# A change to a kernel

A Trainium2 kernel in raw Bass. Each change is traced through the code before it is run; then its result is given, and at the end why.

## The inputs

From the reference program:

~~~python
D_MODEL = 1024
BATCH = 1
SEQ = 2048
DEPTH = 1
F32 = jnp.float32
EPS = 1e-6
N_MEM = 256
D_MIX = D_MODEL
D_A = D_MIX // 4
D_B = D_MIX // 4
D_C = D_MIX // 4
D_D = D_MIX - D_A - D_B - D_C
HG_HEADS = 4
HG_DK = D_A // HG_HEADS
HG_DV = D_A // HG_HEADS
HG_CHUNK = 64
LRU_BLOCKS = 4
LRU_BW = D_B // LRU_BLOCKS
LRU_CONV = 4
LRU_C = 8.0
S5_GROUP = 16
S5_GROUPS = D_C // S5_GROUP
S5_STATE = 64
RW_HEADS = 4
RW_HD = D_D // RW_HEADS
RW_DECAY_LORA = 32
RW_A_LORA = 32
RW_G_LORA = 64
RW_LN_EPS = 64e-5
P_D = 3 * D_D + RW_DECAY_LORA + RW_A_LORA + RW_G_LORA
XA_HEADS = 4
XA_HD = D_MODEL // XA_HEADS
D_FF = 2816
FFN_CONV = 3
IN_SIZES = (D_A, D_A, D_A, D_A, D_B, D_B, D_C, P_D)
P_IN = sum(IN_SIZES)
IN_SPLITS = tuple(int(v) for v in np.cumsum(IN_SIZES)[:-1])
RW_SPLITS = tuple(int(v) for v in np.cumsum((D_D, D_D, D_D, RW_DECAY_LORA, RW_A_LORA, RW_G_LORA))[:-1])
kernel_name = 'hymba_style_hgrn2_rglru_s5_rwkv7_hybrid'
~~~

The reference program's inputs, by name, type and shape:

~~~text
x: float32 [1, 2048, 1024]
mem: float32 [1, 256, 1024]
lb_param: float32 [1, 256]
mix_norm: float32 [1, 1024]
w_in: float32 [1, 1024, 2688]
w_out: float32 [1, 1024, 1024]
hg_norm: float32 [1, 256]
lru_conv_w: float32 [1, 4, 256]
lru_conv_b: float32 [1, 256]
lru_wa: float32 [1, 4, 64, 64]
lru_ba: float32 [1, 4, 64]
lru_wx: float32 [1, 4, 64, 64]
lru_bx: float32 [1, 4, 64]
lru_lam: float32 [1, 4, 64]
lru_norm: float32 [1, 256]
s5_a_re: float32 [1, 16, 64]
s5_a_im: float32 [1, 16, 64]
s5_log_dt: float32 [1, 16]
s5_b_re: float32 [1, 16, 64, 16]
s5_b_im: float32 [1, 16, 64, 16]
s5_c_re: float32 [1, 16, 16, 64]
s5_c_im: float32 [1, 16, 16, 64]
s5_d: float32 [1, 256]
s5_w_glu: float32 [1, 256, 256]
s5_b_glu: float32 [1, 256]
s5_norm: float32 [1, 256]
rw_mu: float32 [1, 896]
rw_w0: float32 [1, 256]
rw_w_up: float32 [1, 32, 256]
rw_a0: float32 [1, 256]
rw_a_up: float32 [1, 32, 256]
rw_g_up: float32 [1, 64, 256]
rw_k_k: float32 [1, 256]
rw_k_a: float32 [1, 256]
rw_r_k: float32 [1, 4, 64]
rw_ln_g: float32 [1, 256]
rw_ln_b: float32 [1, 256]
xa_norm: float32 [1, 1024]
xa_mem_norm: float32 [1, 1024]
xa_wq: float32 [1, 1024, 1024]
xa_wkv: float32 [1, 1024, 2048]
xa_wo: float32 [1, 1024, 1024]
ffn_norm: float32 [1, 1024]
ffn_w_up: float32 [1, 1024, 5632]
ffn_conv_w: float32 [1, 3, 5632]
ffn_conv_b: float32 [1, 5632]
ffn_w_down: float32 [1, 2816, 1024]
final_norm: float32 [1024]
~~~

## The kernel

This version passes the check below. Parts that the changes do not touch are left out, as marked.

~~~python
from contextlib import ExitStack
import concourse.bass as bass
import numpy as np
from concourse import mybir
F32 = mybir.dt.float32
F32R = mybir.dt.float32r
I32 = mybir.dt.int32
ALU = mybir.AluOpType
ACT = mybir.ActivationFunctionType
AX_X = mybir.AxisListType.X
P = 128
SEQ, D_MODEL, N_MEM = 2048, 1024, 256
KT = D_MODEL // P
G2 = 2
TB = 512
NB = SEQ // TB
TC = 128
# ... lines 18 to 23 left out
HD = 64
# ... lines 25 to 36 left out
class Signal:
    def __init__(self, sem, n=1, unit=1, seed=0):
        self.sem, self.n, self.unit, self.seed = sem, n, unit, seed
    def at(self, p, k=None, back=0):
        k = self.n if k is None else k + 1
        return self.sem, p * (self.n * self.unit) + ((self.seed - back) * self.n + k) * self.unit
    def seed_by(self, engine):
        engine.sem_inc(self.sem, self.seed * self.n * self.unit)
class Own:
    def __init__(self, engine, sem, p=0, n=0):
        self.engine, self.sem, self.p, self.n, self.k = engine, sem, p, n, 0
    def done(self, instruction, signal=None, k=0):
        if signal is None:
            instruction.then_inc(self.sem, 1)
            self.k += 1
            self.engine.wait_ge(self.sem, self.p * self.n + self.k)
        else:
            instruction.then_inc(signal.sem, 1)
            self.engine.wait_ge(*signal.at(self.p, k))
    def check(self):
        assert self.k == self.n, f"{self.k} instructions of its own in a pass, {self.n} were said"
def load_constants(nc, ctx, mixers, D):
    def sb(name, shape, dt=F32):
        return ctx.enter_context(nc.sbuf_tensor(name, shape, dt))
# ... lines 61 to 69 left out
    C = {"prm": prm, "ident": cst[:, 0:P], "headones": cst[:, P:2 * P], "ones": cst[:, 2 * P:3 * P], "reset": cst[:, 3 * P:],
# ... lines 71 to 114 left out
def project_and_prepare(nc, ctx, D, C):
    with ExitStack() as mem:
        def sb(name, shape, dt=F32):
            return mem.enter_context(nc.sbuf_tensor(name, shape, dt))
        def bank(name, shape):
            return mem.enter_context(nc.psum_tensor(name, shape, F32))
        def sig(name, n=1, unit=1, seed=0):
            return Signal(nc.alloc_semaphore(name), n, unit, seed)
# ... lines 123 to 126 left out
        hn = [sb(f"hn_{n}", [P, KT, TB], F32R) for n in ("high", "low")]
# ... lines 128 to 176 left out
        def _(sp):
# ... lines 178 to 196 left out
            def run(p, has_next, has_before=True):
                if has_before:
                    sp.wait_ge(*dve_end.at(p - 1))
                    sp.sem_inc(s1_hold, 1)
                    left = list(results(p - 1))
                if has_next:
                    sp.wait_ge(*turned.at(p))
                    sp.sem_inc(s1_hold, 1)
                    load_x(p + 1)
                for n in range(WR, NF + (WR if has_next else 0)):
# ... lines 207 to 210 left out
                    if n == 9:
                        sp.wait_ge(*z_mixed.at(p, 4))
                        sp.sem_inc(s1_hold, 1)
# ... lines 214 to 229 left out
        def _(pool):
            def run(p, has_next):
                for n in range(NF):
                    pool.wait_ge(*w_high_ready.at(p, n))
                    pool.tensor_tensor(w_low[:, n % WR], w_ring[:, n % WR], w_high[:, n % WR], ALU.subtract).then_inc(w_split.sem, 1)
            blocks(nc.gpsimd.Fori, run)
        @block.tensor
        def _(pe):
# ... lines 238 to 248 left out
            def run(p, has_next):
                def for_act(m, lhs, rhs):
                    pe.wait_ge(*(aux_out.at(p, m - 2) if m >= 2 else aux_out.at(p, m + NA - 2, back=1)))
                    pe.matmul(aux_a[:, m % 2], lhs, rhs, start=True, stop=True).then_inc(aux_done.sem, 1)
                def dve_bank_free(m):
                    pe.wait_ge(*(vaux_out.at(p, m - 1) if m else vaux_out.at(p, back=1)))
# ... lines 255 to 285 left out
                for n in range(NF):
                    pe.wait_ge(*(proj_out.at(p, n - 3) if n >= 3 else proj_out.at(p, NF - 3 + n, back=1)))
# ... lines 288 to 310 left out
        def _(act):
# ... lines 312 to 314 left out
            def squares(p):
                own = Own(act, norm_act, p, CB - 1)
# ... lines 317 to 321 left out
            def high(p, n):
                act.wait_ge(*w_in[n % WR].at(p, n // WR))
                act.activation(w_high[:, n % WR], w_ring[:, n % WR], ACT.Copy).then_inc(w_high_ready.sem, 1)
# ... lines 325 to 328 left out
            def run(p, has_next):
                own = Own(act, act_own, p, ACT_OWN)
                act.wait_ge(*dve_end.at(p, back=1))
                act.wait_ge(*vaux_done.at(p, back=1))
                def take(n, dst, func=ACT.Copy):
# ... lines 334 to 340 left out
                for n in range(Z_TILES):
                    if n == 3:
                        act.wait_ge(*r_stored.at(p, back=1))
# ... lines 344 to 352 left out
                act.wait_ge(*stored.at(p, back=1))
                for t in range(G2):
                    take_small(4 + t, T["dg"][:, t], ACT.Copy)
# ... lines 356 to 376 left out
                for t in range(G2):
                    act.activation(T["k"][:, t], T["k"][:, t], ACT.Copy, scale=C["one_minus_lb"][:, t:t + 1])
# ... lines 379 to 399 left out
                for m in range(2 * G2):
# ... lines 401 to 410 left out
                    own.done(act.activation(tok[:, :, m * P:(m + 1) * P], aux_a[:, m % 2].rearrange("p (j n) -> p j n", j=CB),
                                            ACT.Copy), aux_out, 10 + m)
# ... lines 413 to 421 left out
        def _(dve):
# ... lines 423 to 425 left out
            start = Own(dve, sig("s1_dve_start").sem)
# ... lines 427 to 432 left out
            def scale_block(p):
                own = Own(dve, norm_dve, p, 1)
# ... lines 435 to 439 left out
            def gained(p):
                own = Own(dve, gain_dve, p, KT)
                for k in range(KT):
                    dve.wait_ge(*turned.at(p, k))
                    own.done(dve.tensor_scalar(hn[0][:, k], turn[:, k % 2], col("mix_norm", k), None, ALU.mult))
                    dve.scalar_tensor_tensor(hn[1][:, k], turn[:, k % 2], col("mix_norm", k), hn[0][:, k], ALU.mult,
                                             ALU.subtract).then_inc(hn_ready.sem, 1)
            def run(p, has_next):
                own = Own(dve, dve_own, p, 60)
                for n in range(Z_TILES):
                    if n == 3:
                        dve.wait_ge(*r_stored.at(p, back=1))
                    dve.wait_ge(*proj_out.at(p, n))
                    own.done(dve.tensor_copy(z_last[:], z[:, n, TB:]))
                    own.done(dve.tensor_tensor(dz[:], z[:, n, 0:TB], z[:, n, 1:], ALU.subtract))
# ... lines 455 to 467 left out
                dve.wait_ge(*stored.at(p, back=1))
# ... lines 469 to 499 left out
                for t in range(G2):
                    own.done(dve.scalar_tensor_tensor(T["e"][:, t], T["f"][:, t], 0.0, T["e"][:, t], ALU.min, ALU.subtract))
# ... lines 502 to 542 left out
def scan_chunks(nc, ctx, D, C):
    with ExitStack() as mem:
        def sb(name, shape, dt=F32):
            return mem.enter_context(nc.sbuf_tensor(name, shape, dt))
        def bank(name, shape):
            return mem.enter_context(nc.psum_tensor(name, shape, F32))
        def sig(name, n=1, unit=1, seed=0):
            return Signal(nc.alloc_semaphore(name), n, unit, seed)
        H = G2 * 2
        NL = len(LEVELS)
        NI = NL - 2
# ... lines 554 to 565 left out
        small = [sb(f"small{u}", [P, 6, G2]) for u in range(2)]
        grow = sb("grow", [P, G2])
        scores_d = [sb(f"scores_d{u}", [P, 3, H, TC]) for u in range(2)]
# ... lines 569 to 575 stand in the diff
        w = sb("w", [P, 2, G2, HD])
        corner_y = sb("corner_y", [P, H, HD])
        inv = [sb(f"inv{u}", [P, H, TC]) for u in range(2)]
        bk_tok = [sb(f"bk_tok{u}", [P, 2, G2, TC]) for u in range(2)]
        kc_tok = [sb(f"kc_tok{u}", [P, G2, TC]) for u in range(2)]
        rhs = sb("rhs", [P, H, HD])
        sa = sb("sa", [P, H, HD])
# ... lines 583 to 587 left out
        ps_t = bank("ps_t", [P, 2, TB])
        ps_k = bank("ps_k", [P, 2, TB])
        ps_g = bank("ps_g", [P, 2, TB])
        ps_q = bank("ps_q", [P, 2, TB])
        ident, level_mask, pair_mask = C["ident"], C["level_mask"], C["pair_mask"]
        eye = level_mask[:, NI + 1:NI + 2]
        Q, K, CUM, R, KP, KK, B = range(len(SCAN) - 1)
        BR, KPK, KPR = range(3)
# ... lines 596 to 600 left out
        t_done, low_out, corner_out = sig("t_done"), sig("low_out"), sig("corner_out")
        first_inv, off_ready = sig("first_inv"), sig("off_ready", NI)
        kinds_done, kinds_out = sig("kinds_done", 2), sig("kinds_out", 3)
# ... lines 604 to 607 left out
        turned_k, tok_out = sig("turned_k"), sig("tok_out", 1, 1, 1)
        pairs_a, scored_a, raw_used = sig("pairs_a", 2), sig("scored_a", 2), sig("raw_used")
        diag_out = sig("diag_out", 1, 1, 1)
        rhs_done, rhs_ready, sa_done, sa_ready, ds_done = (sig(n) for n in (
# ... lines 612 to 618 stand in the diff
            return slice(q * HD, (q + 1) * HD)
        def slot(q, t):
            return q * G2 + t
        def head(q, t):
            return slice((t * 2 + q) * HD, (t * 2 + q + 1) * HD)
        def heads(mask, n):
            return mask.broadcast_to([P, H, n])
# ... lines 626 to 630 left out
        def _(sp):
# ... lines 632 to 639 left out
                at = bass.ds(p, 1)
                for dst, src in ((va[u][:], D["va"][at]), (vd[u][:], D["vd"][at])):
                    sp.dma_start(dst, src.rearrange("a p b -> (a p) b")).then_inc(v_loaded[u].sem, 16)
# ... lines 643 to 657 stand in the diff
            iterations(run)
            for s in stored:
                sp.wait_ge(*s.at(NCH // 2 - 1))
        @block.gpsimd
        def _(pool):
# ... lines 663 to 666 left out
            def prepare(p, k, u):
                pool.wait_ge(*loaded[u].at(k))
                q, kk, cum = feats[u][:, Q], feats[u][:, K], feats[u][:, CUM]
                for part in PARTS:
                    for m in part:
                        b = LEVELS[m]
                        (c0, c1), (x0, x1) = sides(cum, b), sides(halves[u][:, m], b)
                        middle = c0[:, :, :, b - 1:b].broadcast_to([P, G2, TC // (2 * b), b])
                        pool.tensor_tensor(x0, middle, c0, ALU.subtract)
                        last = pool.tensor_tensor(x1, c1, middle, ALU.subtract)
# ... lines 677 to 685 left out
            def run(i, k, u, steps, has_b):
                if steps > 0:
                    n = i + 1
                    pool.wait_ge(*low_out.at(n))
                    pool.wait_ge(*inv_out.at(n - 1)) if has_b else None
                    for m in range(NI):
                        pool.tensor_tensor(off[:, m], low[:], heads(level_mask[:, m + 1:m + 2], HD), ALU.mult).then_inc(off_ready.sem, 1)
                if steps > 1:
# ... lines 694 to 700 left out
        def _(act):
            act.wait_ge(C["prepared"], 1)
            for s in (cx_out, tok_out, oy_out, diag_out):
# ... lines 704 to 716 left out
                    act.activation(kc[u][:, t], cum[:, t], ACT.Exp, bias=cum[:, t, TC - 1:TC], scale=-1.0)
                act.activation(small[u][:, 5], cum[:, :, TC - 1], ACT.Exp).then_inc(exp_qk.sem, 1)
            def exp_halves(p, u, n):
# ... lines 720 to 733 stand in the diff
                                   scale=-1.0).then_inc(rhs_ready.sem, 1)
                if has_a:
                    for g in range(2):
                        act.wait_ge(*x0_done.at(n, g))
                        act.activation(invs[:, g, 0].rearrange("p t n -> p (t n)"), ps_g[:, g, P:2 * P], ACT.Copy).then_inc(x0_out.sem, 1)
                if has_b:
                    act.wait_ge(*sa_done.at(i))
                    act.activation(sa[:].rearrange("p h n -> p (h n)"), ps_t[:, 1, 0:H * HD], ACT.Copy).then_inc(sa_ready.sem, 1)
                for level in range(NI - 1):
                    if has_a:
                        for g in range(2):
                            act.wait_ge(*x_done.at(n, 2 * level + g))
                            act.activation(invs[:, g].rearrange("p a t n -> p (a t n)"), ps_g[:, g, P:3 * P], ACT.Copy).then_inc(x_out.sem, 1)
                    if level == 0 and has_prep:
                        exp_halves(i + 2, u, 0)
                    if level == 1 and has_b:
                        act.wait_ge(*out_done.at(i))
                        act.wait_ge(*stored[u].at(k, back=1))
                        act.activation(oy[u][:].rearrange("p k t n -> p (k t n)"), ps_t[:, 0], ACT.Copy).then_inc(oy_out.sem, 1)
                    if level == 2 and has_prep:
# ... lines 754 to 756 left out
                    if level == 3 and has_prep:
                        prepare_a(i + 2, u)
                if has_a:
                    for g in range(2):
                        act.wait_ge(*x_done.at(n, 2 * (NI - 1) + g))
                    act.activation(invs[0:HD, :, 0].rearrange("p g t n -> p g (t n)"), ps_g[0:HD, :, P:2 * P], ACT.Copy)
                    for j in range(2):
# ... lines 764 to 769 stand in the diff
                    act.wait_ge(*cx_done.at(n))
                    act.activation(inv[v][0:HD, :, HD:].rearrange("p (g t) n -> p g t n", g=2),
                                   ps_g[0:HD, :, P:2 * P].rearrange("p g (t n) -> p g t n", t=G2), ACT.Copy, scale=-1.0).then_inc(cx_out.sem, 1)
                    act.wait_ge(*scored_a.at(n, 1))
                    for j in range(2):
                        last = act.activation(scores_a[v][rows(j), :, rows(j)], diag_a[rows(j)], ACT.Copy)
                    last.then_inc(diag_out.sem, 1)
            act.wait_ge(*loaded[0].at(0))
            prepare_d(0, 0)
# ... lines 779 to 784 stand in the diff
            start = Own(dve, own["start"])
            dve.wait_ge(C["prepared"], 1)
            zeros = [x[u][:] for u in range(2) for x in (state_a, state_d, scores_a, scores_d, inv)]
            for x in (*zeros, diag_a[:], cs[0][:, :, 0:1], cs[1][:, :, 0:1]):
                last = dve.memset(x, 0.0)
            start.done(last)
            dve.wait_ge(C["loaded"], C["loaded_n"])
# ... lines 792 to 798 stand in the diff
                dve.tensor_scalar(s[:, 0], mid, -DECAY, None, ALU.mult)
                dve.tensor_scalar(s[:, 1], mid, DECAY, None, ALU.mult)
                dve.tensor_tensor(s[:, 2], cs[u][:, :, TC], mid, ALU.subtract).then_inc(mids.sem, 1)
            def prepare_kr(p, u):
# ... lines 803 to 813 left out
            def state_steps(i, u):
                me = Own(dve, own["dve_b"], i, 2)
                dve.tensor_tensor(grow[:], small[u][:, 4], small[1 - u][:, 3], ALU.mult)
                me.done(dve.tensor_tensor(grown_a[:], state_a[u][:], small[u][:, 5].rearrange("p (t n) -> p t n", n=1).broadcast_to([P, G2, HD]),
                                          ALU.mult))
                dve.wait_ge(*ds_done.at(i))
                b = ps_t[:, 1]
                me.done(dve.tensor_tensor(grown_d[:], b[:, 2 * P:3 * P].rearrange("p (t n) -> p t n", t=G2), state_d[u][:], ALU.add))
                dve.tensor_tensor(state_a[1 - u][:], b[:, 3 * P:].rearrange("p (t n) -> p t n", t=G2), grown_a[:], ALU.add)
                dve.tensor_tensor(state_d[1 - u][:], grown_d[:], grow[:].rearrange("p (t n) -> p t n", n=1).broadcast_to([P, G2, HD]),
                                  ALU.mult).then_inc(states.sem, 1)
                me.check()
            def kind(v, c, at):
                m = 0 if c == KPK else 1
                mask = pair_mask[:, m:m + 1].bitcast(I32).rearrange("p a (b n) -> p a b n", b=1).broadcast_to([P, 2, G2, TC])
                dve.copy_predicated(scores_d[v][:, c].rearrange("p (q t) n -> p q t n", q=2), mask,
                                    ps_k[:, :, at:at + G2 * TC].rearrange("p q (t n) -> p q t n", t=G2)).then_inc(kinds_out.sem, 1)
            def pick(me, m, at):
                mask = level_mask[:, m:m + 1].bitcast(I32).rearrange("p a (b n) -> p a b n", b=1).broadcast_to([P, 2, G2, HD])
                return dve.copy_predicated(diag_a[:].rearrange("p (q t) n -> p q t n", q=2), mask,
                                           ps_q[:, :, at * P:(at + 1) * P].rearrange("p q (t n) -> p q t n", t=G2))
            def wait_own(me, last):
# ... lines 836 to 855 stand in the diff
                    kind(v, BR, G2 * TC)
                    multiply(0)
                    hold(*kinds_done.at(n, 1))
                    kind(v, KPR, 0)
                    multiply(1)
                    hold(*pairs_a.at(n, 0))
                    hold(*diag_out.at(n, back=1))
# ... lines 863 to 866 left out
                if has_b and has_a:
                    state_steps(i, u)
                if has_a:
                    multiply(2)
                if has_prep:
                    prepare_mid(i + 2, k + 1, u)
                if has_a:
                    multiply(3)
                if has_prep:
# ... lines 876 to 878 left out
                if has_a:
# ... lines 880 to 884 left out
                    wait_own(me, pick(me, 3, 0))
                    wait_own(me, pick(me, 4, 1))
                    pick(me, 5, 2).then_inc(scored_a.sem, 1)
# ... lines 888 to 896 stand in the diff
        def _(pe):
            pe.wait_ge(C["loaded"], C["loaded_n"])
# ... lines 899 to 905 stand in the diff
                hold(kr_ready.at(n))
                hold(oy_out.at(n, back=2))
                hold(states.at(n, back=2))
                for t in range(G2):
                    for q, j in ((0, 0), (1, 1), (0, 1), (1, 0)):
                        pe.matmul(ps_t[rows(j), q, t * HD:(t + 1) * HD], bk[v][rows(q), 0, t, rows(j)], kr[v][rows(q), t, 0, rows(j)],
                                  start=True, stop=True)
                for t in range(G2):
                    for q in range(2):
                        mm = pe.matmul(ps_t[0:HD, q, (G2 + t) * HD:(G2 + t + 1) * HD], bk[v][rows(q), 0, t, 0:HD],
                                       kr[v][rows(q), t, 0, HD:], start=True, stop=True)
                mm.then_inc(t_done.sem, 1)
            def kind(v, c, at):
                for t in range(G2):
                    for q in range(2):
                        mm = pe.matmul(ps_k[:, q, at + t * TC:at + (t + 1) * TC], bk[v][rows(q), 0 if c == BR else 1, t],
                                       kr[v][rows(q), t, 0 if c == KPK else 1], start=True, stop=True)
                return mm
            def first_inverse(n):
                hold(first_inv.at(n))
                hold(cx_out.at(n, back=1))
                for g in range(2):
                    for t in range(G2):
                        for j, r in blocks():
                            mm = pe.matmul(ps_g[r, g, P + t * HD:P + (t + 1) * HD], invs[r, g, 1, t], ident[r, r], start=True, stop=True)
                    mm.then_inc(x0_done.sem, 1)
            def off_times(n, level):
                hold(off_ready.at(n, level))
                for g in range(2):
                    hold(x_out.at(n, 2 * (level - 1) + g) if level else x0_out.at(n, g))
                    for t in range(G2):
                        for j, r in blocks():
                            mm = pe.matmul(ps_g[r, g, t * HD:(t + 1) * HD], off[r, level, slot(g, t)], invs[r, g, 0, t], start=True, stop=True)
                    mm.then_inc(y_done.sem, 1)
            def new_inverse(n, level):
                for g in range(2):
                    hold(w_ready.at(n, 2 * level + g))
                    for t in range(G2):
                        for j, r in blocks():
                            pe.matmul(ps_g[r, g, P + t * HD:P + (t + 1) * HD], invs[r, g, 1, t], w[r, g, t], start=True, stop=True)
                        for j, r in blocks():
                            mm = pe.matmul(ps_g[r, g, 2 * P + t * HD:2 * P + (t + 1) * HD], w[r, g, t], invs[r, g, 1, t], start=True, stop=True)
                    mm.then_inc(x_done.sem, 1)
            def corner_times(n):
# ... lines 950 to 956 stand in the diff
                for g in range(2):
                    for t in range(G2):
                        mm = pe.matmul(ps_g[0:HD, g, P + t * HD:P + (t + 1) * HD], corner_y[HD:, slot(g, t)], inv[v][HD:, slot(g, t), HD:],
# ... lines 960 to 974 left out
            def right_sides(i, k, u):
                hold(states.at(i, back=1))
                hold(v_loaded[u].at(k))
                hold(kinds_out.at(i))
                for t in range(G2):
                    for q in range(2):
                        to = ps_t[:, q, 2 * P + t * HD:2 * P + (t + 1) * HD]
                        pe.matmul(to, scores_d[u][:, KPK, slot(q, t)], vd[u][:, head(q, t)], start=True, stop=False)
                        mm = pe.matmul(to, kr[u][rows(q), t, 0], state_d[u][rows(q), t], start=False, stop=True)
                mm.then_inc(rhs_done.sem, 1)
            def solved(i, u):
                hold(rhs_ready.at(i))
                hold(cx_out.at(i))
                for h in range(H):
                    mm = pe.matmul(ps_t[:, 1, h * HD:(h + 1) * HD], inv[u][:, h], rhs[:, h], start=True, stop=True)
                mm.then_inc(sa_done.sem, 1)
            def grown(i, u):
                hold(sa_ready.at(i))
                hold(tok_out.at(i))
                for t in range(G2):
                    for q in range(2):
                        pe.matmul(ps_t[rows(q), 1, 3 * P + t * HD:3 * P + (t + 1) * HD], kc_tok[u][:, t, rows(q)], va[u][:, head(q, t)],
                                  start=True, stop=True)
                for t in range(G2):
                    for q in range(2):
                        to = ps_t[rows(q), 1, 2 * P + t * HD:2 * P + (t + 1) * HD]
                        pe.matmul(to, bk_tok[u][:, 1, t, rows(q)], vd[u][:, head(q, t)], start=True, stop=False)
                        mm = pe.matmul(to, bk_tok[u][:, 0, t, rows(q)], sa[:, slot(q, t)], start=False, stop=True)
                mm.then_inc(ds_done.sem, 1)
            def outputs(i, u):
                hold(qk_ready.at(i))
                hold(diag_out.at(i))
                for part, state, x in ((0, state_a[u], qc[u]), (1, state_d[u], None)):
                    for t in range(G2):
                        for q in range(2):
                            pe.matmul(ps_t[rows(q), 0, (part * G2 + t) * TC:(part * G2 + t + 1) * TC], state[rows(q), t],
                                      kr[u][rows(q), t, 1] if part else x[rows(q), t], start=part == t == 0, stop=False, skip_group_check=True)
                for part, t, lhs, scores in [(part, t, lhs, scores) for t in range(G2)
                                             for part, lhs, scores in ((0, va, scores_a[u]), (1, sa, scores_d[u][:, BR]), (1, vd, scores_d[u][:, KPR]))]:
                    for q in range(2):
                        mm = pe.matmul(ps_t[rows(q), 0, (part * G2 + t) * TC:(part * G2 + t + 1) * TC],
# ... lines 1016 to 1029 stand in the diff
                    if not has_a:
                        hold(oy_out.at(i, back=1))
                    right_sides(i, k, u)
                if has_a:
# ... lines 1034 to 1036 left out
                if has_a:
                    new_inverse(n, 0)
                    hold(kinds_out.at(n, 1))
                    kind(v, KPR, 0).then_inc(kinds_done.sem, 1)
# ... lines 1041 to 1050 left out
                if has_a:
# ... lines 1052 to 1054 left out
                if has_a:
# ... lines 1056 to 1066 left out
                    pairs(v, 3, 0)
                    pairs(v, 2, 1)
                    new_inverse(n, 3)
                    pairs(v, 1, 2)
# ... lines 1071 to 1078 stand in the diff
        def sb(name, shape, dt=F32):
            return mem.enter_context(nc.sbuf_tensor(name, shape, dt))
        def sig(name, n=1, unit=1, seed=0):
            return Signal(nc.alloc_semaphore(name), n, unit, seed)
# ... lines 1083 to 1122 left out
        t_done, t_out = sig("taps_done", 4), sig("taps_out", 4)
# ... lines 1124 to 1149 left out
        def _(act):
            me = Own(act, own_a)
# ... lines 1152 to 1158 left out
            for n in range(NBANK):
                act.wait_ge(*u_turned.at(0, n))
                act.activation(u_g[:, 2 * n:2 * n + 2].rearrange("p g n -> p (g n)"), ps[:, n], ACT.Copy).then_inc(u_out.sem, 1)
            for n in range(4):
                act.wait_ge(*wt_done.at(0, n))
                act.activation(w_in[:, 4 * n:4 * n + 4].rearrange("p g n -> p (g n)"), ps[:, 4 + n], ACT.Copy).then_inc(wt_out.sem, 1)
            for n in range(NBANK):
                act.wait_ge(*v_done.at(0, n))
                act.activation(h[:, 2 * n:2 * n + 2, 1:], ps[:, n].rearrange("p (g n) -> p g n", g=2), ACT.Copy).then_inc(v_out.sem, 1)
# ... lines 1168 to 1184 left out
        def _(dve):
            me = Own(dve, own_v)
            tt, ts, stt = dve.tensor_tensor, dve.tensor_scalar, dve.scalar_tensor_tensor
            ADD, SUB, MUL = ALU.add, ALU.subtract, ALU.mult
# ... lines 1189 to 1229 left out
            def wide(x):
                return x.rearrange("p (g c) -> p g c", c=1).broadcast_to([P, NG, GC])
# ... lines 1232 to 1244 left out
            def make_step(n):
# ... lines 1246 to 1257 left out
                me.done(tt(step[n % 2][:].rearrange("p g (a m) -> p g a m", a=2),
                           corner[:].rearrange("p (b a m) -> p b a m", a=2, b=1).broadcast_to([P, NG, 2, NP]),
                           c.rearrange("p g (a b) -> p g a b", b=1).broadcast_to([P, NG, 2, NP]), MUL), m_ready, n)
            make_step(0)
            for n in range(4):
                dve.wait_ge(*t_done.at(0, n))
# ... lines 1264 to 1305 left out
        def _(pe):
# ... lines 1307 to 1317 left out
            for n in range(4):
# ... lines 1319 to 1325 left out
                mm.then_inc(t_done.sem, 1)
# ... lines 1327 to 1377 left out
def mix_out(nc, ctx, D, C):
    with ExitStack() as mem:
        def sb(name, shape, dt=F32):
            return mem.enter_context(nc.sbuf_tensor(name, shape, dt))
        def sig(name, n=1, unit=1, seed=0):
            return Signal(nc.alloc_semaphore(name), n, unit, seed)
        D_HALF = D_MODEL // 2
# ... lines 1385 to 1387 left out
        w = [sb(f"w_out_{n}", [P, KT, D_MODEL], F32R) for n in ("high", "low")]
# ... lines 1389 to 1392 left out
        mix = [[sb(f"mix_{n}{u}", [P, KT, TC], F32R) for n in ("high", "low")] for u in range(2)]
# ... lines 1394 to 1409 left out
        def tiles(fori, parts, first):
            first()
# ... lines 1412 to 1419 left out
        def _(sp):
# ... lines 1421 to 1428 left out
            def hold(at):
                sp.wait_ge(*at)
                sp.sem_inc(sp_hold, 1)
# ... lines 1432 to 1434 left out
            def first():
# ... lines 1436 to 1451 left out
            tiles(nc.sync.Fori, parts, first)
# ... lines 1453 to 1455 left out
        def _(pe):
# ... lines 1457 to 1466 left out
            def first():
# ... lines 1468 to 1471 left out
            def parts(p, i, u, has_before, has_next, has_after):
# ... lines 1473 to 1475 left out
                pe.wait_ge(*S["h1_ready"].at(p, back=2))
# ... lines 1477 to 1484 left out
            tiles(nc.tensor.Fori, parts, first)
        @block.gpsimd
        def _(pool):
            def finish(p, u):
                pool.wait_ge(*S["rstd"].at(p))
                o = whole[u][:, 0:G2]
                Own(pool, own_pool, p, 1).done(pool.tensor_tensor(o, oy[u][:, 0], head_var[:, 0], ALU.mult))
# ... lines 1492 to 1497 left out
        def _(act):
# ... lines 1499 to 1507 left out
            def high(p, u):
                act.wait_ge(*S["y_mixed"].at(p))
                act.wait_ge(*S["o_mixed"].at(p))
                act.wait_ge(*S["w_done"].at(p, back=2))
                act.activation(mix[u][0][:], whole[u][:], ACT.Copy).then_inc(S["mix_high"].sem, 1)
            def first():
# ... lines 1514 to 1516 left out
                for j in range(PIECES):
                    at = slice(j * PK, (j + 1) * PK)
                    act.wait_ge(*w_in[j].at(0))
                    act.activation(w[0][:, at], w_raw[:, at], ACT.Copy).then_inc(w_high.sem, 1)
# ... lines 1521 to 1534 left out
        def _(dve):
# ... lines 1536 to 1557 left out
            def low(p, u):
                dve.wait_ge(*S["mix_high"].at(p))
                dve.tensor_tensor(mix[u][1][:], whole[u][:], mix[u][0][:], ALU.subtract).then_inc(S["mixed"].sem, 1)
# ... lines 1561 to 1573 left out
            def first():
                centre(0, 0)
                finish(0, 0)
                for j in range(PIECES):
                    at = slice(j * PK, (j + 1) * PK)
                    dve.wait_ge(*w_high.at(0, j))
                    dve.tensor_tensor(w[1][:, at], w_raw[:, at], w[0][:, at], ALU.subtract).then_inc(w_split.sem, 1)
# ... lines 1581 to 1584 left out
def attend_memory(nc, ctx, D, C):
    with ExitStack() as mem:
        def sb(name, shape, dt=F32):
            return mem.enter_context(nc.sbuf_tensor(name, shape, dt))
        def sig(name, n=1, unit=1, seed=0):
            return Signal(nc.alloc_semaphore(name), n, unit, seed)
        MT = N_MEM // P
        KVT = 2 * KT
        HDT = XA_HD // P
        D_HALF = D_MODEL // 2
# ... lines 1595 to 1597 left out
        with ExitStack() as pre:
# ... lines 1599 to 1623 left out
            with nc.Block() as block:
# ... lines 1625 to 1638 left out
                def _(act):
# ... lines 1640 to 1646 left out
                    for n in range(KVT):
                        act.wait_ge(*kv_done.at(0, n))
                        act.activation(kv[:, n], ps[:, n % 4, 0:N_MEM], ACT.Copy).then_inc(kv_out.sem, 1)
                    for n in range(4 * XA_HEADS):
                        act.wait_ge(*vw_done.at(0, n))
                        h, j, half = n // 4, n // 2 % 2, n % 2
                        act.activation(val_w[0][:, h * MT + j, half * D_HALF:(half + 1) * D_HALF], ps[:, 4 + n % 4],
                                       ACT.Copy).then_inc(vw_high.sem, 1)
                @block.vector
                def _(dve):
# ... lines 1657 to 1668 left out
                    for n in range(4 * XA_HEADS):
# ... lines 1670 to 1674 left out
                        dve.tensor_tensor(low, src, high, ALU.subtract).then_inc(kw_out.sem, 1)
                    for n in range(4 * XA_HEADS):
                        dve.wait_ge(*vw_high.at(0, n))
                        h, j, half = n // 4, n // 2 % 2, n % 2
                        high, low = (x[:, h * MT + j, half * D_HALF:(half + 1) * D_HALF] for x in val_w)
                        dve.tensor_tensor(low, ps[:, 4 + n % 4], high, ALU.subtract).then_inc(vw_out.sem, 1)
# ... lines 1681 to 1747 left out
        own = {n: sig("s3_own_" + n).sem for n in ("dve_soft", "dve_n1", "dve_n2", "dve_hn", "sp_hold")}
# ... lines 1749 to 1760 left out
        def _(sp):
# ... lines 1762 to 1764 left out
            def hold(at):
                sp.wait_ge(*at)
                sp.sem_inc(own["sp_hold"], 1)
# ... lines 1768 to 1875 left out
        def _(dve):
# ... lines 1877 to 1890 left out
            def turned_hn(p):
                me = Own(dve, own["dve_hn"], p, 2)
                for b in range(2):
# ... lines 1894 to 1898 left out
                    dve.tensor_tensor(hn_t[1][:, at], hn_full[:, at], hn_t[0][:, at], ALU.subtract).then_inc(S[f"hn_out{b}"].sem, 1)
            def turned_h2(p):
                dve.wait_ge(*h3_stored.at(p, back=1))
# ... lines 1902 to 1909 left out
            def parts(i, c, has_two_before, has_before, has_next, has_two_next):
# ... lines 1911 to 1928 left out
                for b in range(2):
                    dve.wait_ge(*S[f"p_high{b}"].at(p))
                    at = slice(4 * b, 4 * b + 4)
                    dve.tensor_tensor(prob_t[1][:, at], ps_m[:, b].rearrange("p (k n) -> p k n", k=4), prob_t[0][:, at],
                                      ALU.subtract).then_inc(S[f"p_out{b}"].sem, 1)
# ... lines 1934 to 1943 left out
def gated_mlp(nc, ctx, D, C):
    with ExitStack() as mem:
        def sb(name, shape, dt=F32):
            return mem.enter_context(nc.sbuf_tensor(name, shape, dt))
        def sig(name, n=1, unit=1, seed=0):
            return Signal(nc.alloc_semaphore(name), n, unit, seed)
# ... lines 1950 to 1992 left out
        def _(sp):
            for s in loaded:
                sp.sem_inc(s.sem, FF_T * 16)
            stored.seed_by(sp)
            def slot(p, j, u):
                sp.wait_ge(*split.at(p, j - 2))
                sp.sem_inc(s4_hold, 1)
                return loads[:, u]
# ... lines 2001 to 2013 left out
            def run(p, has_next):
                feature_tiles(nc.sync.Fori, lambda f, i, u, more: load_up(p, f + 2, u) if more else None)
                sp.wait_ge(*stored.at(p, back=1))
                sp.sem_inc(s4_hold, 1)
                sp.dma_start(h3[:], D["h2"][bass.ds(p * TB, TB)].rearrange("(t p) n -> p t n", p=P)).then_inc(h2_in.sem, 16)
                for f in range(FF_T):
# ... lines 2020 to 2022 left out
                    sp.dma_start(slot(p, down(f, has_next), f % 2)[:, 0:D_MODEL], D["w_down"][f]).then_inc(loaded[f % 2].sem, 16)
# ... lines 2024 to 2026 left out
                for t in range(CB):
                    sp.wait_ge(*out_ready.at(p, t))
                    sp.sem_inc(s4_hold, 1)
# ... lines 2030 to 2033 left out
        def _(pe):
# ... lines 2035 to 2037 left out
            def run(p, has_next):
                def up(f, i, u, more):
                    pe.wait_ge(*split.at(p, UP + f))
                    pe.wait_ge(*up_out.at(p, f - 2))
                    for g in range(2):
                        if g:
                            pe.wait_ge(*added.at(p, back=1))
# ... lines 2045 to 2049 left out
                pe.wait_ge(*added.at(p, 1, back=1))
                pe.sem_inc(own_hold_pe, 1)
# ... lines 2052 to 2069 left out
        def _(act):
            act.sem_inc(high.sem, 2 * FF_T)
            up_out.seed_by(act)
            def take(p, index, u, dst, n):
                act.wait_ge(*loaded[u].at(p, index))
                act.activation(dst, loads[:, u, 0:n], ACT.Copy).then_inc(high.sem, 1)
# ... lines 2076 to 2087 left out
            def run(p, has_next):
                own = Own(act, own_act, p, CB)
                def tile(f, i, u, more):
                    act.wait_ge(*hidden_ready.at(p, f - 2))
                    act.wait_ge(*up_done.at(p, 2 * f + 1))
                    act.activation(raw[:, u, :, 2:], ps[:, 2 * u:2 * u + 2], ACT.Copy).then_inc(up_out.sem, 1)
# ... lines 2094 to 2100 left out
                    act.activation(hidden[0][:, bass.ds(f, 1)].rearrange("p a n -> p (a n)"), gate[:],
                                   ACT.Copy).then_inc(hidden_high.sem, 1)
# ... lines 2103 to 2113 left out
                act.sem_inc(squared.sem, 1)
# ... lines 2115 to 2122 left out
        def _(dve):
            dve.sem_inc(split.sem, 2 * FF_T)
# ... lines 2125 to 2128 left out
            def low(p, j, dst, high_part, u, n=2 * D_MODEL):
                dve.wait_ge(*high.at(p, j))
                dve.tensor_tensor(dst, loads[:, u, 0:n], high_part, ALU.subtract).then_inc(split.sem, 1)
# ... lines 2132 to 2148 left out
            def run(p, has_next):
                def tile(f, i, u, more):
# ... lines 2151 to 2153 left out
                    dve.sem_inc(own_hold_dve, 1)
                    own.done(dve.tensor_copy(raw[:, u, :, 0:2], tail))
                    dve.sem_inc(own_hold_dve, 1)
# ... lines 2157 to 2167 left out
                    dve.tensor_tensor(at[1], gate[:], at[0], ALU.subtract).then_inc(hidden_ready.sem, 1)
# ... lines 2169 to 2215 left out
    at, n = {}, 0
    for name, a in parts.items():
        at[name] = n
        n += a.shape[1]
    return np.ascontiguousarray(np.concatenate(list(parts.values()), 1)), at
def constants():
    t = np.arange(P)
    heads = (t[:, None] // HD == t[None] // HD)
# ... lines 2224 to 2271 left out
def build(nc, D):
    with ExitStack() as ctx:
        with ExitStack() as mixers:
            C = load_constants(nc, ctx, mixers, D)
# ... lines 2276 to 2294 left out
~~~

## The check

Each version is built for the chip and then run in the instruction-level simulator with its race detector on. The run must end, and the outputs must be finite and agree with the reference within bounds. A version can fail by a data race, a semaphore race, a deadlock, NaN or inf, wrong values, a read of memory that it has not written, or a refusal by the build. The simulator fills memory that was never written with NaN and refuses most reads of bytes that still belong to an earlier tile.

## Change 1, to the kernel above

~~~diff
--- before.py
+++ after.py
@@ -569,7 +569,7 @@
         diag_a = sb("diag_a", [P, H, HD])
         scores_a = [sb(f"scores_a{u}", [P, H, TC]) for u in range(2)]
         low = sb("low", [P, H, HD])
-        corner_d = sb("corner_d", [P, H, HD])
+        corner_d = [sb(f"corner_d{u}", [P, H, HD]) for u in range(2)]
         first = sb("first_off", [P, H, HD])
         off = sb("off", [P, NI, H, HD])
         invs = sb("invs", [P, 2, 2, G2, HD])
@@ -612,7 +612,7 @@
             "rhs_done", "rhs_ready", "sa_done", "sa_ready", "ds_done"))
         states, out_done, oy_out = sig("states", 1, 1, 2), sig("out_done", 1, 1, 2), sig("oy_out", 1, 1, 2)
         stored = [sig(f"oy_stored{u}", 1, 16, 1) for u in range(2)]
-        own = {n: sig("s2_own_" + n).sem for n in ("dve_a", "dve_b", "start", "hold_dve", "hold_pe", "hold_sp")}
+        own = {n: sig("s2_own_" + n).sem for n in ("dve_a", "dve_b", "start")}
         block = mem.enter_context(nc.Block())
         LAST = NCH - 1
         def rows(q):
@@ -643,15 +643,12 @@
             def run(i, k, u, steps, has_b):
                 if steps > 0:
                     sp.wait_ge(*out_done.at(i + 1, back=2))
-                    sp.sem_inc(own["hold_sp"], 1)
                     load_v(i + 1, 1 - u)
                 if steps > 2:
                     sp.wait_ge(*raw_used.at(i + 1))
-                    sp.sem_inc(own["hold_sp"], 1)
                     load(i + 3, 1 - u)
                 if has_b:
                     sp.wait_ge(*oy_out.at(i))
-                    sp.sem_inc(own["hold_sp"], 1)
                     sp.dma_start(D["oy"][bass.ds(i, 1)].rearrange("a p k t n -> (a p) k t n"), oy[u][:]).then_inc(stored[u].sem, 16)
             for u in range(2):
                 load(u, u)
@@ -720,14 +717,14 @@
                 act.wait_ge(*exponents.at(p, n))
                 at = slice(0, 3) if n == 0 else slice(3, NL)
                 act.activation(halves[u][:, at], halves[u][:, at], ACT.Exp).then_inc(exp_a.sem, 1)
+            def triangles_out(n, v):
+                act.wait_ge(*t_done.at(n))
+                act.activation(low[:].rearrange("p (q t) n -> p q (t n)", q=2), ps_t[:, :, 0:G2 * HD], ACT.Copy).then_inc(low_out.sem, 1)
+                act.activation(corner_d[v][0:HD].rearrange("p (q t) n -> p q (t n)", q=2), ps_t[0:HD, :, G2 * HD:2 * G2 * HD],
+                               ACT.Copy).then_inc(corner_out.sem, 1)
             def run(i, k, u, steps, has_b):
                 n, v = i + 1, 1 - u
                 has_a, has_prep = steps > 0, steps > 1
-                if has_a:
-                    act.wait_ge(*t_done.at(n))
-                    act.activation(low[:].rearrange("p (q t) n -> p q (t n)", q=2), ps_t[:, :, 0:G2 * HD], ACT.Copy).then_inc(low_out.sem, 1)
-                    act.activation(corner_d[0:HD].rearrange("p (q t) n -> p q (t n)", q=2), ps_t[0:HD, :, G2 * HD:2 * G2 * HD],
-                                   ACT.Copy).then_inc(corner_out.sem, 1)
                 if has_b:
                     act.wait_ge(*rhs_done.at(i))
                     act.activation(rhs[:].rearrange("p (q t) n -> p q (t n)", q=2), ps_t[:, :, 2 * G2 * HD:3 * G2 * HD], ACT.Copy,
@@ -764,6 +761,8 @@
                         last = act.activation(inv[v][rows(j), :, rows(j)].rearrange("p (g t) n -> p g t n", g=2),
                                               ps_g[rows(j), :, 2 * P:3 * P].rearrange("p g (t n) -> p g t n", t=G2), ACT.Copy)
                     last.then_inc(inv_out.sem, 1)
+                    if has_prep:
+                        triangles_out(n + 1, u)
                     act.wait_ge(*turned_k.at(n))
                     act.activation(bk_tok[v][:].rearrange("p a t n -> p (a t n)"), ps_k[:, 0], ACT.Copy)
                     act.activation(kc_tok[v][:].rearrange("p t n -> p (t n)"), ps_k[:, 1, 0:G2 * TC], ACT.Copy).then_inc(tok_out.sem, 1)
@@ -779,6 +778,7 @@
             exp_halves(0, 0, 0)
             exp_halves(0, 0, 1)
             prepare_a(0, 0)
+            triangles_out(0, 0)
             iterations(run)
         @block.vector
         def _(dve):
@@ -792,7 +792,6 @@
             states.seed_by(dve)
             def hold(sem, value):
                 dve.wait_ge(sem, value)
-                dve.sem_inc(own["hold_dve"], 1)
             def prepare_mid(p, k, u):
                 dve.wait_ge(*loaded[u].at(k))
                 mid, s = cs[u][:, :, 1 + MID], small[u]
@@ -836,20 +835,21 @@
                 last.then_inc(me.sem, 1)
                 me.k += 1
                 hold(me.sem, me.p * me.n + me.k)
+            def start_inverse(n):
+                dve.wait_ge(*low_out.at(n))
+                me.done(dve.tensor_tensor(first[:], low[:], heads(level_mask[:, 0:1], HD), ALU.mult))
+                dve.tensor_tensor(invs[:, :, 1], eye.rearrange("p a (b n) -> p a b n", b=1).broadcast_to([P, 2, G2, HD]),
+                                  first[:].rearrange("p (g t) n -> p g t n", g=2), ALU.subtract).then_inc(first_inv.sem, 1)
+            me = Own(dve, own["dve_a"])
             def run(i, k, u, steps, has_b):
                 n, v = i + 1, 1 - u
                 has_a, has_prep = steps > 0, steps > 1
-                me = Own(dve, own["dve_a"], n, 6)
                 def multiply(level):
                     for g in range(2):
                         dve.wait_ge(*y_done.at(n, 2 * level + g))
                         dve.tensor_tensor(w[:, g], eye.broadcast_to([P, G2, HD]), ps_g[:, g, 0:P].rearrange("p (t n) -> p t n", t=G2),
                                           ALU.subtract).then_inc(w_ready.sem, 1)
                 if has_a:
-                    dve.wait_ge(*low_out.at(n))
-                    me.done(dve.tensor_tensor(first[:], low[:], heads(level_mask[:, 0:1], HD), ALU.mult))
-                    dve.tensor_tensor(invs[:, :, 1], eye.rearrange("p a (b n) -> p a b n", b=1).broadcast_to([P, 2, G2, HD]),
-                                      first[:].rearrange("p (g t) n -> p g t n", g=2), ALU.subtract).then_inc(first_inv.sem, 1)
                     hold(*out_done.at(n, back=2))
                     hold(*kinds_done.at(n, 0))
                     kind(v, KPK, 0)
@@ -888,9 +888,11 @@
                     dve.wait_ge(*cy_done.at(n))
                     dve.tensor_copy(corner_y[HD:].rearrange("p (g t) n -> p g (t n)", g=2), ps_g[HD:, :, 0:P]).then_inc(cy_out.sem, 1)
                 if has_prep:
+                    start_inverse(n + 1)
                     prepare_qk(i + 2, u)
             prepare_mid(0, 0, 0)
             prepare_kr(0, 0)
+            start_inverse(0)
             prepare_qk(0, 0)
             iterations(run)
         @block.tensor
@@ -899,7 +901,6 @@
             out_done.seed_by(pe)
             def hold(at):
                 pe.wait_ge(*at)
-                pe.sem_inc(own["hold_pe"], 1)
             def blocks():
                 return ((j, rows(j)) for j in range(2))
             def triangles(n, v):
@@ -950,7 +951,7 @@
                 hold(inv_out.at(n))
                 for g in range(2):
                     for t in range(G2):
-                        mm = pe.matmul(ps_g[HD:, g, t * HD:(t + 1) * HD], corner_d[0:HD, slot(g, t)], invs[0:HD, g, 0, t], start=True, stop=True)
+                        mm = pe.matmul(ps_g[HD:, g, t * HD:(t + 1) * HD], corner_d[n % 2][0:HD, slot(g, t)], invs[0:HD, g, 0, t], start=True, stop=True)
                 mm.then_inc(cy_done.sem, 1)
             def corner_inverse(n, v):
                 hold(cy_out.at(n))
@@ -1016,14 +1017,14 @@
                                        sa[:, slot(q, t)] if lhs is sa else lhs[u][:, head(q, t)], scores[:, slot(q, t)],
                                        start=False, stop=True, skip_group_check=True)
                 mm.then_inc(out_done.sem, 1)
+            def first_kinds(n, v):
+                hold(tok_out.at(n, back=1))
+                kind(v, KPK, 0)
+                kind(v, BR, G2 * TC).then_inc(kinds_done.sem, 1)
             def run(i, k, u, steps, has_b):
                 n, v = i + 1, 1 - u
-                has_a = steps > 0
+                has_a, has_prep = steps > 0, steps > 1
                 if has_a:
-                    triangles(n, v)
-                    hold(tok_out.at(n, back=1))
-                    kind(v, KPK, 0)
-                    kind(v, BR, G2 * TC).then_inc(kinds_done.sem, 1)
                     hold(corner_out.at(n))
                     first_inverse(n)
                 if has_b:
@@ -1071,8 +1072,12 @@
                     pairs(v, 0, 3).then_inc(pairs_a.sem, 1)
                     off_times(n, 4)
                     new_inverse(n, 4)
+                    if has_prep:
+                        triangles(n + 1, u)
                     corner_times(n)
                     corner_inverse(n, v)
+                if has_prep:
+                    first_kinds(n + 1, u)
             iterations(run)
 def state_space(nc, ctx, D, C):
     with ExitStack() as mem:
~~~

### Trace

Step 1. The hunks, in order.
- `corner_d` becomes a list of two `[P, H, HD]` buffers, which adds 1 KiB per partition.
- `own` loses `hold_dve`, `hold_pe` and `hold_sp`.
- SP `run`: three `sem_inc` lines go, and the waits stay.
- ACT: the `t_done` wait and the copies to `low` and `corner_d` move into `triangles_out(n, v)`.
- ACT `run`: `triangles_out(n + 1, u)` is called after `inv_out`, under `has_prep`.
- ACT prologue: `triangles_out(0, 0)` comes after `prepare_a(0, 0)`.
- DVE `hold` loses its increment.
- DVE: `start_inverse(n)` takes the `low_out` wait, the `first` multiply and the `invs[:, :, 1]` write. `me` becomes one `Own(dve, own["dve_a"])` outside `run`.
- DVE tail: `start_inverse(n + 1)` under `has_prep`. DVE prologue: `start_inverse(0)`.
- PE `hold` loses its increment.
- PE `corner_times` reads `corner_d[n % 2]`.
- PE: `first_kinds` is defined. The block of `triangles(n, v)` and the first kinds leaves the head of `run`.
- PE tail: `triangles(n + 1, u)` after `new_inverse(n, 4)`, and `first_kinds(n + 1, u)` at the end, both under `has_prep`. `iterations(run)` follows.

Step 2. What are the index values of the trips? `iterations` itself is left out. The printed prologues prepare chunk 0 (`prepare_a(0, 0)`, `prepare_mid(0, 0, 0)`), and `run` prepares `i + 2`. SP loads chunks 0 and 1 ahead, then `load(i + 3, 1 - u)`. So the first trip has i = -1, u = 1, n = 0, v = 0, with `has_b` false. It prepares chunk 1. A middle trip i = 4 has n = 5 and prepares 6. In the last trip i = LAST, steps is 0 and only the b part runs.

Step 3. Are the removed hold semaphores still named anywhere? SP, DVE and PE each lose every printed use in this function. They only counted, and nothing printed waits on them. The waits themselves remain, so no ordering leaves with them.

Step 4. Does `me` with p = 0, n = 0 count rightly? `wait_own` waits for `me.p * me.n + me.k`, which is now `me.k`, a running Python count. `start_inverse(0)` brings it to 1, and each later `done` or `wait_own` adds one. That is right only when the trips are unrolled in Python. `iterations(run)` takes no `Fori`, while `blocks(nc.gpsimd.Fori, run)` and `tiles(nc.sync.Fori, ...)` do, which points to unrolling. Under that reading `corner_d[n % 2]` is also an ordinary list index. No `me.check()` is printed for this `me`. The body of `iterations` is left out, so this is as far as the text carries.

Step 5. Does the two-buffer `corner_d` match between writer and reader? The prologue writes `corner_d[0]` for n = 0. In trip i = -1, `triangles_out(1, 1)` writes `corner_d[1]`, while `corner_times(0)` reads `corner_d[0]`. At i = 4, u = 0, `triangles_out(6, 0)` writes slot 0 and `corner_times(5)` reads slot 1. The parities agree. Writer and reader both use partitions 0 to HD - 1.

Step 6. The moved producer: who raises `t_done` for chunk 0? ACT runs `triangles_out(0, 0)`, whose first line is `act.wait_ge(*t_done.at(0))`. `t_done` is `sig("t_done")`, with n = 1, unit = 1, seed = 0. `at(0)` gives 0 + (0 + 1) * 1 = 1. The only printed increment is `mm.then_inc(t_done.sem, 1)` inside PE `triangles`.

Step 7. Where does PE call `triangles`? The old call `triangles(n, v)` at the head of `run` gave n = 0 in trip i = -1. That line is deleted. The new call is `triangles(n + 1, u)`, which in the same trip is `triangles(1, 1)`. The smallest n it can be given is therefore 1. ACT and DVE gained prologue calls for chunk 0. On PE the text after the last call reads `first_kinds(n + 1, u)` and then `iterations(run)`, adjacent in the hunk. Between `def first_kinds` and `def run` nothing is called either. The start of the PE function, from `out_done.seed_by(pe)` to `def triangles`, is shown in the diff and holds no call.

Step 8. Could a left-out PE line make the call? Left-out lines are unchanged from the passing version, where the head of `run` already called `triangles(n, v)` once per chunk. A second call there would have doubled `t_done`. So no hidden call for chunk 0 fits the passing code.

Step 9. Following the first trip on PE: `has_a` is true, and the first instruction is `hold(corner_out.at(0))`, a wait for `corner_out` >= 1. Its increment is in ACT's `triangles_out`, behind the `t_done` >= 1 wait. PE reaches its first `triangles` only after `first_inverse(0)` and five `new_inverse` calls, all behind this hold. So PE waits for ACT, and ACT waits for PE, with both counts at 0. No seed covers it: the printed `seed_by` lines name `out_done` on PE and `states` on DVE. The ACT seeding loop names only `cx_out, tok_out, oy_out, diag_out`.

Step 10. The DVE side of the same trip: `start_inverse(0)` waits for `low_out` >= 1, which is raised by the same ACT function. DVE stops there too, before `prepare_qk(0, 0)`. Even past the first wait, `kinds_done.at(0, 0)` would never be met in order, because `first_kinds` also starts at n = 1. That is a second missing piece with the same root.

Step 11. The other moved access, briefly. `triangles(n + 1, u)` writes `ps_t` columns 0 to 4 * HD - 1 in both banks. It holds `oy_out.at(n + 1, back=2)`; `oy_out` is seeded with 2, so this asks for the copy of chunk n - 1 = i, which ACT makes at level 1 of the same trip. That wait can be met. ACT's read of `low` is replaced by a write after `inv_out`. GPSIMD's reads of `low` for chunk n raised `off_ready`, which PE consumed before `x_done` level 4, and ACT waits for that. No earlier fault shows here.

Step 12. Could anything fail before the stall? Until then the engines run constants, `project_and_prepare`, loads and the preparation of chunk 0. The changed lines add no access to those. The added 1 KiB is small, and the total cannot be formed from the printed lines.

Step 13. Weighing. The missing chunk 0 call of `triangles` on PE closes a cycle on every schedule: PE on `corner_out`, ACT on `t_done`, DVE on `low_out`. The dependence of `me` on unrolling is only a possibility and would bite later. The forecast is that the run stops at the start of the chunk scan and never ends.

Verdict before the run: it deadlocks (chance of passing: 3 in 100).

### Result

The version deadlocked.

~~~text
DeadlockException: Deadlock detected!
simulate(): machine quiescent with 32 timeline(s) still parked — deadlock:
  core 0 I-3561: parked on SemWait { wait: SyncWait { sync_type: semaphore, id: 138, ant_name: Some("raw_used"), wait_mode: sem_ge_imm, wait_value: Some(1), wait_reg: None }, receive_overhead_ns: 0 }
  core 0 I-3716: parked on SemWait { wait: SyncWait { sync_type: semaphore, id: 117, ant_name: Some("low_out"), wait_mode: sem_ge_imm, wait_value: Some(1), wait_reg: None }, receive_overhead_ns: 35 }
  core 0 I-4329: parked on SemWait { wait: SyncWait { sync_type: semaphore, id: 116, ant_name: Some("t_done"), wait_mode: sem_ge_imm, wait_value: Some(1), wait_reg: None }, receive_overhead_ns: 8 }
[cut]
~~~

## Trying a fix

Steps 7 and 9 found it. I-4329, parked on `t_done` (138 belongs to `raw_used`) for value 1, is ACT's `triangles_out(0, 0)`. I-3716 on `low_out` is Pool's wait in `run`, in the first trip. The message is cut. PE needs prologue calls of both `triangles(0, 0)` and `first_kinds(0, 0)`.

~~~diff
--- before.py
+++ after.py
@@ -1079,4 +1079,6 @@
                 if has_prep:
                     first_kinds(n + 1, u)
+            triangles(0, 0)
+            first_kinds(0, 0)
             iterations(run)
 def state_space(nc, ctx, D, C):
~~~

PE then raises `t_done` and `kinds_done` for chunk 0 before `corner_out.at(0)`, once each. The seeds cover `oy_out`, `states` and `tok_out`, and DVE calls `prepare_kr(0, 0)` before it waits for `low_out`. No memory is added. Later trips ask for `states` and `oy_out` up to chunk i, both raised in time. The remaining risk is a race hidden by the deadlock, in left-out lines or from the removed increments. Chance of passing: 86 in 100.

The patched version passed the check.

The run confirms that chunk 0's missing calls were the whole fault, though neither added line was tested alone and the patched version was not run on a chip. The patch cures it and gives up nothing: later trips keep the move one chunk ahead.

## Why change 1 failed

The deciding rule comes from the code: an increment cannot meet a wait when its producer must first pass a wait that only a line behind the waiter's own wait can meet. Before the change, PE called `triangles(n, v)` ahead of `hold(corner_out.at(n))` in every trip with `has_a`, chunk 0 included. The Trainium skill's page "Debugging Trainium Hangs" names unsatisfiable semaphore waits as a usual cause, so a chip would hang too (not run).

The trace in hindsight. Steps 6 to 9 decided it, and they hold.

Step 11 is false in "ACT's read of `low` is replaced by a write": ACT never reads `low` in the printed lines. It wrote it before the change and writes it after; the printed readers are Pool's `off` multiplies and DVE's `first` multiply.

Step 13 counts DVE in the cycle. The cycle is PE and ACT alone: DVE, stopped on `low_out`, only waits behind ACT, and PE's parked wait on `corner_out` does not depend on DVE.

Step 10's second missing piece is real by the code: with `triangles(0, 0)` alone, DVE would stay at `kinds_done.at(0, 0)` (not run). The patched version supplies both.

Steps 2 and 4 rested on the left-out `iterations`, and step 8 inferred that no hidden call exists. The pass bears out the running count in `me` and the index `corner_d[n % 2]`, and with them the unrolling that both rest on.

To carry over. When a change moves work one chunk ahead across engines, list for each engine the call that handles chunk 0 before the loop, and check that the producer of every prologue wait can reach its increment without passing a wait that is met only behind the waiter's own wait. A wait on the waiter's seeds or earlier increments is allowed, as `triangles(0, 0)` shows with `oy_out`.
